# A change to a kernel

A Trainium2 kernel in raw Bass. Each change is traced through the code before it is run; then its result is given, and at the end why.

## The inputs

From the reference program:

~~~python
D_MODEL = 1024
BATCH = 1
SEQ = 256
DEPTH = 2
GRID_W = 64
N_META = 16
HEAD_DIM = 64
N_Q_HEADS = D_MODEL // HEAD_DIM
N_KV_HEADS = 4
GROUP = N_Q_HEADS // N_KV_HEADS
QKV_WIDTH = (N_Q_HEADS + 2 * N_KV_HEADS) * HEAD_DIM
Q_BLOCK = 128
ROPE_AXIS = HEAD_DIM // 2
ROPE_THETA = 10000.0
D_RNN = D_MODEL
N_RG_BLOCKS = 4
RG_BW = D_RNN // N_RG_BLOCKS
CONV_W = 4
CONV_LEFT = 2
RG_C = 8.0
D_FF = 2816
N_ATTN = (DEPTH + 1) // 2
N_REC = DEPTH // 2
NORM_EPS = 1e-6
kernel_name = "hybrid_gqa_rglru_macaron_encoder"
_drawn_inputs = setup_inputs
def setup_inputs(seed: int = 0) -> dict:
    key = jax.random.key(seed)
    ks = jax.random.split(key, 20)
    nrm = lambda k, shape, fan_in: jax.random.normal(k, shape, jnp.float32) * (fan_in ** -0.5)
    a0 = jax.random.uniform(ks[14], (N_REC, 2, D_RNN), jnp.float32, 0.9, 0.999)
    return {
        "x": jax.random.normal(ks[0], (BATCH, SEQ, D_MODEL), jnp.float32),
        "meta_tokens": jax.random.normal(ks[1], (N_META, D_MODEL), jnp.float32),
        "norm_gains": 1.0 + 0.05 * jax.random.normal(ks[2], (DEPTH, 6, D_MODEL), jnp.float32),
        "ffn_w_in": nrm(ks[3], (DEPTH, 2, D_MODEL, 2 * D_FF), D_MODEL),
        "ffn_w_out": nrm(ks[4], (DEPTH, 2, D_FF, D_MODEL), D_FF),
        "attn_w_qkv": nrm(ks[5], (N_ATTN, D_MODEL, QKV_WIDTH), D_MODEL),
        "attn_q_gain": 1.0 + 0.05 * jax.random.normal(ks[6], (N_ATTN, HEAD_DIM), jnp.float32),
        "attn_k_gain": 1.0 + 0.05 * jax.random.normal(ks[7], (N_ATTN, HEAD_DIM), jnp.float32),
        "attn_w_o": nrm(ks[8], (N_ATTN, N_Q_HEADS * HEAD_DIM, D_MODEL), N_Q_HEADS * HEAD_DIM),
        "rec_w_in": nrm(ks[9], (N_REC, D_MODEL, 2 * D_RNN), D_MODEL),
        "rec_conv_w": nrm(ks[10], (N_REC, CONV_W, D_RNN), CONV_W),
        "rec_conv_b": 0.01 * jax.random.normal(ks[11], (N_REC, D_RNN), jnp.float32),
        "rec_gate_w": nrm(ks[12], (N_REC, 2, 2, N_RG_BLOCKS, RG_BW, RG_BW), RG_BW),
        "rec_gate_b": 0.01 * jax.random.normal(ks[13], (N_REC, 2, 2, D_RNN), jnp.float32),
        "rec_lambda": jnp.log(a0) - jnp.log1p(-a0),
        "rec_w_out": nrm(ks[15], (N_REC, D_RNN, D_MODEL), D_RNN),
    }
def setup_inputs(seed=0):
    import zlib
    import numpy as np
    out = dict(_drawn_inputs(seed))
    spreads = {}
    factors = {'rec_conv_b': 4.296, 'rec_gate_b': 34.252}
    for name, (base, spread) in spreads.items():
        noise = np.random.default_rng([zlib.crc32(name.encode()), seed]).standard_normal(out[name].shape)
        drawn = base * np.exp(spread * noise) if base else spread * noise
        out[name] = __import__('jax').numpy.asarray(drawn.astype(out[name].dtype))
    for name, factor in factors.items():
        out[name] = (out[name] * factor).astype(out[name].dtype)
    return out
~~~

## The kernel

This version passes the check below. Parts that the changes do not touch are left out, as marked.

~~~python
from contextlib import ExitStack
import numpy as np
import concourse.bass as bass
from concourse import mybir
ALU = mybir.AluOpType
ACT = mybir.ActivationFunctionType
F32 = mybir.dt.float32
F32R = mybir.dt.float32r
AX_X = mybir.AxisListType.X
P = 128
D = 1024
KC = D // P
SEQ = 256
META = 16
L = SEQ + META
FF = 2816
FC = FF // P
HD = 64
NKV = 4
GROUP = 4
QT_N = D // P
KT_N = NKV * HD // P
QKT = KT_N + QT_N
# ... lines 24 to 28 left out
EPS = 1e-6
# ... lines 30 to 33 left out
KT = 96
KTOK = [0, KT, L - KT]
OVERLAP = 2 * KT - KTOK[2]
FFN_IN_UNITS = FC
FFN_OUT_UNITS = 4 * len(OUT_K)
FFN_UNITS = FFN_IN_UNITS + FFN_OUT_UNITS
U_QKV = FFN_UNITS
U_WO = U_QKV + 6
U_FFN = [0, U_WO + 4, U_WO + 4 + FFN_UNITS, 0]
# ... lines 43 to 52 left out
C_ID, C_ONES, C_BONES, C_ROT, C_COS, C_SIN = 0, P, P + 1, P + 3, 2 * P + 3, 2 * P + 3 + L
# ... lines 54 to 56 left out
STEPS_S = 5
STEPS = NKV * STEPS_S
def first_tile(step):
    j, q = divmod(step, STEPS_S)
    return 9 * j + max(0, 2 * q - 1)
def turning():
    plan, last = [], {0: 0, 1: 0, 2: 0}
    for s in range(STEPS):
        j, q = divmod(s, STEPS_S)
        if q == 0:
            used = [(0, min(last, key=lambda b: last[b]))]
        else:
            banks = ((0, 1), (1, 2))[q % 2]
            used = sorted(enumerate(banks), key=lambda eb: last[eb[1]])
        plan.append([(e, b, last[b]) for e, b in used])
        for e, b in used:
            last[b] = s + 1
    return plan
TURN = turning()
def pair_of(step):
# ... lines 77 to 82 stand in the diff
    half = HD // 2
    for m in range(P):
        if m % HD < half:
            c[m + half, C_ROT + m] = -1.0
        else:
            c[m - half, C_ROT + m] = 1.0
    for half_tile in range(2):
        c[half_tile * HD:(half_tile + 1) * HD, C_BONES + half_tile] = 1.0 / HD
# ... lines 91 to 102 left out
def build(nc, x, meta, gains, ffn_in, ffn_out, w_qkv, q_gain, k_gain, w_o, rec_in, conv_w, conv_b,
          gate_w, gate_b, lam, rec_out, consts, out):
    ctx = ExitStack()
    with ctx:
        def sb(name, shape, dt=F32):
            return ctx.enter_context(nc.sbuf_tensor(name, shape, dt))
        def sem(name):
            return ctx.enter_context(nc.semaphore(name))
        h = sb("h", [P, KC, L])
        xh, xl = sb("xh", [P, KC, L], F32R), sb("xl", [P, KC, L], F32R)
        raw = sb("raw", [P, WEIGHT_SLOTS, UNIT_TILES * P])
        wh = sb("wh", [P, WEIGHT_SLOTS, UNIT_TILES * P], F32R)
        wl = sb("wl", [P, WEIGHT_SLOTS, UNIT_TILES * P], F32R)
        mg = sb("mg", [P, KC, L])
        cst = sb("cst", [P, C_N])
        vec_a = sb("vec_a", [P, 96])
        vec_h = sb("vec_h", [P, 96])
        vec_b = sb("vec_b", [P, VB])
        tmp = sb("tmp", [P, 8, L])
        pad = sb("pad", [P, 2, L + 4])
        sqb = sb("sqb", [P, 2, L])
        sqh = sb("sqh", [P, 2, L])
        acc = sb("acc", [P, L])
        hacc = sb("hacc", [P, L])
        r = sb("r", [P, L])
        rc_pre = sb("rc_pre", [KT, 3])
        rc_post = sb("rc_post", [KT, 3])
# ... lines 130 to 136 stand in the diff
        c8 = sb("c8", [P, 2, KC])
        qg = sb("qg", [P, 2])
        nmax = sb("nmax", [P, NKV * 9])
        rsum = sb("rsum", [P, NKV * 9])
        rinv = sb("rinv", [P, NKV * 9])
        prow = sb("prow", [P, 4, L])
        with nc.sbuf_tensor("ah", [P, FC, L], F32R) as ah, nc.sbuf_tensor("al", [P, FC, L], F32R) as al:
            pass
        with nc.sbuf_tensor("tok_in", [P, 3, D], F32) as tok_in, nc.sbuf_tensor("vrow", [96, 2, P], F32) as vrow:
            pass
        with nc.sbuf_tensor("qt", [P, QT_N, L], F32) as qt, nc.sbuf_tensor("kd", [P, NKV, L], F32) as kd, \
                nc.sbuf_tensor("vt", [KT, 3, NKV * HD], F32) as vt, nc.sbuf_tensor("pt", [KT, 2, 3, GROUP, L], F32) as pt:
            pass
        with nc.sbuf_tensor("xch", [P, 2, 2, L], F32R) as xch, nc.sbuf_tensor("xcl", [P, 2, 2, L], F32R) as xcl, \
                nc.sbuf_tensor("xc", [P, 2, 2, L], F32) as xc, nc.sbuf_tensor("gr", [P, 2, 2, 2, L], F32) as gr, \
                nc.sbuf_tensor("gi", [P, 2, 2, 2, L], F32) as gi, nc.sbuf_tensor("gw", [P, 2, 2, 2, L], F32) as gw, \
                nc.sbuf_tensor("gm", [P, 2, 2, 2, L], F32) as gm:
            pass
        ctx.enter_context(nc.sbuf_tensor("region", [P, 2 * FC * L], F32))
        with nc.psum_tensor("score_odd", [P, 2, 512], F32) as score_odd, nc.psum_tensor("flipped", [P, 3, 512], F32) as flipped, \
                nc.psum_tensor("weighed", [P, 512], F32) as weighed, nc.psum_tensor("score_even", [P, 2, 512], F32) as score_even:
            pass
        bank = [ctx.enter_context(nc.psum_tensor(f"bank{i}", [P, 512], F32)) for i in range(8)]
        SUM_POST, SUM_PRE = bank[6], bank[7]
        SC = 384
        QSUM, ROTB, QSCALE = bank[5], bank[3], bank[4]
        SCORE = (score_even, score_odd)
        ident = cst[:, C_ID:C_ID + P]
        rotm = cst[:, C_ROT:C_ROT + P]
        head_mean_w = cst[:, C_BONES:C_BONES + 2]
        mean_w = cst[:, C_ONES:C_ONES + 1]
        cos = cst[:, C_COS:C_COS + L]
        sin = cst[:, C_SIN:C_SIN + L]
        qp, qs, qn, qc = tmp[:, 0:2, :], tmp[:, 2:4, :], tmp[:, 4:6, :], tmp[:, 6:8, :]
        gp, sl, up, aa = qp, qs, qn, qc
        ys = tmp
        h_tok, y_tok = (v[:, :, :].rearrange("p c l -> p (c l)")[:, 0:2 * D].rearrange("p (t c) -> p t c", t=2) for v in (mg, tmp))
        last_gain = prow[:, :, :].rearrange("p c l -> p (c l)")[:, 0:D]
        junk = pad[:, :, :].rearrange("p c l -> p (c l)")[:, 0:D // 2]
        s_in, s_vec = sem("gains_landed"), sem("vectors_landed")
        table_loaded, warm_set = sem("table_loaded"), sem("warm_set")
        s_rope = sem("rotary_tables_landed")
        s_xin = sem("tokens_landed")
        landed = [sem(f"landed{i}") for i in range(WEIGHT_SLOTS)]
        wh_ready, w_ready, out_unit_used = sem("wh_ready"), sem("w_ready"), sem("out_unit_used")
        vecs_t, x_trans = sem("vecs_transposed"), sem("x_transposed")
        lam_a, lam_v = sem("lambda_act"), sem("lambda_dve")
        h_ready, xh_ready, x_ready = sem("h_ready"), sem("xh_ready"), sem("x_ready")
        hsq_ready, hacc_step, pre_sum, pre_root, rc_ready, r_spread, r_ready = (sem(n) for n in (
            "hsq_ready", "hacc_step", "pre_sum", "pre_root", "rc_ready", "r_spread", "r_ready"))
        gu_done, gate_scaled, silu_done, up_scaled, a_full, ah_ready, a_ready = (sem(n) for n in (
            "gu_done", "gate_scaled", "silu_done", "up_scaled", "a_full", "ah_ready", "a_ready"))
        proj_done, sq_ready, mg_ready, acc_step, post_sum, post_root, rt_ready, rt_spread, mg_scaled = (sem(n) for n in (
            "proj_done", "sq_ready", "mg_ready", "acc_step", "post_sum", "post_root", "rt_ready", "rt_spread", "mg_scaled"))
        qk_done, q_squared, q_gained, q_sum, q_step, q_root, q_rot, q_cos, q_sin, q_roped, q_spread, q_final = (sem(n) for n in (
            "qk_done", "q_squared", "q_gained", "q_sum", "q_step", "q_root", "q_rot", "q_cos", "q_sin", "q_roped", "q_spread", "q_final"))
        v_done, rsq_ready, v_ready, k_dup = (sem(n) for n in ("v_done", "rsq_ready", "v_ready", "k_dup"))
        s_done, nmax_ready, p_exp, p_inv, p_norm, t_done, pt_ready, pv_done, oh_ready, o_ready = (sem(n) for n in (
            "s_done", "nmax_ready", "p_exp", "p_inv", "p_norm", "t_done", "pt_ready", "pv_done", "oh_ready", "o_ready"))
        xr_done, pad_zero, xr_scaled, conv_step, xch_ready, xcl_ready = (sem(n) for n in (
            "xr_done", "pad_zero", "xr_scaled", "conv_step", "xch_ready", "xcl_ready"))
        g_done, sig_done, exp_done, tanh_done, rec_step, root_done, ix_done, b_done, scan_done, ysum_done = (sem(n) for n in (
            "g_done", "sig_done", "exp_done", "tanh_done", "rec_step", "root_done", "ix_done", "b_done", "scan_done", "ysum_done"))
        e_done, e_scaled, gelu_done, y_full, yh_ready, y_ready = (sem(n) for n in (
            "e_done", "e_scaled", "gelu_done", "y_full", "yh_ready", "y_ready"))
        s_out, s_gain = sem("out_stored"), sem("last_gain_landed")
        h_turned, h_turned_copied = sem("h_turned"), sem("h_turned_copied")
        last_unit_used, y_done, y_squared, y_sum, y_root, y_gained = (sem(n) for n in (
# ... lines 205 to 210 stand in the diff
        for u in range(UNITS):
            gates = U_REC <= u < U_ROUT and REC_ORDER[u - U_REC][0] == "g"
            count[u % WEIGHT_SLOTS] += 64 if gates else 16
            landed_at.append(count[u % WEIGHT_SLOTS])
        def slot(u):
            return u % WEIGHT_SLOTS
# ... lines 217 to 238 left out
        def _(sp):
# ... lines 240 to 244 left out
            def ffn(n):
# ... lines 246 to 262 left out
                with sp.Fori(0, 4) as it:
                    k0 = 0
                    for j, kn in enumerate(OUT_K):
                        load(u0 + FFN_IN_UNITS + j, it, kn, vout[:, k0:k0 + kn, bass.ds(256 * it, 256)])
                        k0 += kn
            def last_out(vout):
                sp.wait_ge(pv_done, 2 * NKV)
                sp.wait_ge(xr_done, KC)
                sp.dma_start(last_gain, gains[1, 5:6, :].broadcast_to([P, D])).then_inc(s_gain, 16)
                for half in range(2):
                    for j, kn in enumerate(LAST_K):
# ... lines 274 to 277 left out
            def vectors():
# ... lines 279 to 282 left out
                for row, gain in ((V_QG, q_gain), (V_KG, k_gain)):
                    sp.dma_start(vrow[row:row + 1, 1, :].rearrange("a (n p) -> a n p", n=2),
                                 gain.rearrange("(a b p) -> a b p", a=1, b=1).broadcast_to([1, 2, HD])).then_inc(s_vec, 16)
# ... lines 286 to 291 left out
            for j, c0 in enumerate((1024, 1280, 0, 256, 512, 768)):
                load(U_QKV + j, 0, KC, v[:, :, c0:c0 + 256])
            v = w_o.rearrange("(k p) c -> p k c", p=P)
            for j in range(4):
                load(U_WO + j, 0, KC, v[:, :, 256 * j:256 * j + 256])
# ... lines 297 to 299 left out
            for j, what in enumerate(REC_ORDER):
# ... lines 301 to 320 left out
        def _(pe):
# ... lines 322 to 373 left out
            def spread_r(n):
                pe.wait_ge(rc_ready, n + 1)
                spread(SUM_PRE, rc_pre).then_inc(r_spread, 1)
            def ffn(n):
# ... lines 378 to 381 left out
                for step in ([tiles[0] + tiles[1]] if n else tiles[1:]):
                    for k in range(KC):
                        if k == 0 and n == 0:
                            pe.wait_ge(w_half, 2)
                        elif k == (0 if n else 4):
                            pe.wait_ge(w_ready, step[-1][1] + 1)
# ... lines 388 to 430 left out
                def group(g, it, banks, check):
                    k0 = 0
                    for j, kn in enumerate(OUT_K):
                        pe.wait_ge(w_ready, v0 + 4 * g + j + 1 + WEIGHT_SLOTS * it)
                        for m in range(2):
# ... lines 436 to 445 left out
                            elif m == 1:
# ... lines 447 to 453 left out
            def mean_of_projection(pj):
                first = True
                for ready, value, squares in ((acc_step, ACC * pj + ACC, acc[:, :]),
                                              (sq_ready, 8 * pj + 7, sqb[:, 0, :]), (sq_ready, 8 * pj + 8, sqb[:, 1, :])):
                    pe.wait_ge(ready, value)
                    for c, a in enumerate(KTOK):
                        last = pe.matmul(SUM_POST[0:KT, SC + c:SC + c + 1], squares[:, a:a + KT], mean_w,
# ... lines 461 to 467 left out
            def projection(pj, u0, ready, step, part):
                t0 = PROJ_T0[pj]
                for g in range(4):
# ... lines 471 to 474 left out
                    for k, m in order:
                        if g == 3 and k == 0:
                            pe.wait_ge(mg_ready, 8 * pj + m + 1)
                        if g == 0 and m == 0:
                            if k == 4 and pj == 4:
                                keep_warm(56, bank[6])
                            pe.wait_ge(ready, k // step + 1)
# ... lines 482 to 486 left out
            def turn_h(i):
                t, half = divmod(i, 2)
# ... lines 489 to 518 left out
            def attention():
                pe.wait_ge(w_ready, U_QKV + 2)
                for k in range(KC):
                    values = [(bank[2 + c][0:KT, 0:NKV * HD], a) for c, a in enumerate(KTOK)]
                    wv_h, wv_l = (v[:, slot(U_QKV + 1), k * 256:(k + 1) * 256] for v in (wh, wl))
                    chunk([(bank[m][:, 0:L], U_QKV, 2 * k + m) for m in range(KT_N)], k, 1, 0, (xh, wv_h, wv_l, values), qk_done)
                    for dst, a in values:
# ... lines 526 to 537 stand in the diff
                    if t:
                        pe.wait_ge(q_sin, t)
                    pe.matmul(ROTB[:, 0:L], rotm, qp[:, t % 2, :], start=True, stop=True).then_inc(q_rot, 1)
                def spread_scale(t):
                    pe.wait_ge(q_step, 3 * t + 3)
                    if t:
                        pe.wait_ge(q_final, t)
                    spread(QSCALE, hs[:, t].rearrange("p c g -> p (c g)"), 2).then_inc(q_spread, 1)
                def scores(s):
                    j, q = divmod(s, STEPS_S)
                    if s >= 2:
# ... lines 549 to 555 stand in the diff
                                             kd[o:o + HD, j, :], start=True, stop=True)
                    else:
                        j, i, half = pair_of(s)
                        for e in range(2):
                            o = HD * e
                            last = pe.matmul(dst[:, e, 0:L], qt[o:o + HD, 2 * j + i, P * half:P * half + P],
                                             kd[o:o + HD, j, :], start=True, stop=True)
                    last.then_inc(s_done, 1)
                def turn(s):
                    for i, (e, b, placed) in enumerate(TURN[s]):
                        if placed:
                            pe.wait_ge(pt_ready, placed)
                        pe.wait_ge(p_norm, first_tile(s) + i + 1)
                        for c, k0 in enumerate(KTOK):
                            last = pe.transpose(flipped[0:KT, b, P * c:P * c + P], prow[:, 2 * (s % 2) + e, k0:k0 + KT], ident)
                        last.then_inc(t_done, 1)
                def weigh(s):
# ... lines 573 to 577 left out
                    for c in range(3):
                        for e in range(2):
                            last = pe.matmul(weighed[HD * e:HD * e + HD, cols], vt[:, c, HD * j:HD * j + HD],
                                             pt[:, j % 2, c, 2 * i + e, cols], start=c == 0, stop=c == 2, skip_group_check=True)
                    if half:
                        last.then_inc(pv_done, 1)
                pe.wait_ge(s_rope, 16)
                for t in range(KT_N, QKT):
                    if t % 2 == 0:
                        pe.wait_ge(w_ready, U_QKV + 2 + (t - KT_N) // 2 + 1)
                    pe.wait_ge(q_gained, t - 1)
# ... lines 589 to 619 stand in the diff
                    if s >= 1 and (s - 1) % STEPS_S:
                        weigh(s - 1)
                begin_wo(6, 7)
                weigh(STEPS - 1)
            def begin_wo(k0, k1):
                pe.wait_ge(w_ready, U_WO + 1)
                if k0 == 0:
                    pe.wait_ge(p_exp, first_tile(STEPS - 1))
                for k in range(k0, k1):
                    pe.wait_ge(o_ready, k + 1)
                    for m in range(2):
                        product(bank[PROJ_BANKS[1][0][m]][:, 0:L], U_WO, 2 * k + m, xh[:, k, :], xl[:, k, :], k == 0, False)
            def recurrent():
# ... lines 633 to 641 left out
                for j, what in enumerate(REC_ORDER[2:], 2):
# ... lines 643 to 672 left out
            for _ in range(WARM):
                pe.matmul(bank[0][:, 0:P], pad[:, 0, 0:P], pad[:, 0, 0:P], start=True, stop=True)
            pe.wait_ge(s_in, 16)
            pe.wait_ge(s_xin, 64)
            for c in range(KC):
                if c >= 4:
                    pe.wait_ge(h_ready, c - 3)
                for t, (a, n) in enumerate(TOK):
# ... lines 681 to 688 left out
            projection(1, U_WO, o_ready, 1, lambda high, c: (xh if high else xl)[:, c, :])
# ... lines 690 to 697 left out
        def _(act):
# ... lines 699 to 703 left out
            def x_high(n, c):
# ... lines 705 to 707 left out
                act.activation(xh[:, c, t0:L], h[:, c, t0:L], ACT.Copy, scale=vec_a[:, g:g + 1]).then_inc(xh_ready, 1)
# ... lines 709 to 717 left out
            def root_of_h(n):
                act.wait_ge(pre_sum, n + 1)
                act.activation(rc_pre[:, :], SUM_PRE[0:KT, SC:SC + 3], ACT.Sqrt, bias=EPS).then_inc(pre_root, 1)
            def square_tile(pj, m, b, it=0):
# ... lines 722 to 727 left out
                if isinstance(it, int):
                    act.activation(mg[:, m, t0:L], bank[b][:, t0:L], ACT.Copy, scale=gains_of[:, g:g + 1]).then_inc(mg_ready, 1)
                else:
                    act.activation(mg[:, bass.ds(2 * it + m, 1), t0:L].rearrange("p a l -> p (a l)"), bank[b][:, t0:L],
                                   ACT.Copy, scale=gains_of[:, bass.ds(2 * it + g, 1)]).then_inc(mg_ready, 1)
            def root_of_projection(pj):
                act.wait_ge(post_sum, pj + 1)
                act.activation(rc_post[:, :], SUM_POST[0:KT, SC:SC + 3], ACT.Sqrt, bias=EPS).then_inc(post_root, 1)
# ... lines 736 to 741 left out
            def lambda_exponents():
# ... lines 743 to 745 left out
                act.activation(small[:, 1, :], small[:, 0, :], ACT.Exp, scale=-1.0).then_inc(lam_a, 1)
            def ffn(n, after):
# ... lines 748 to 805 left out
                def next_unit(g, j, it, freed):
                    if g < 3:
                        high(u0 + FFN_IN_UNITS + 4 * g + j + 4, it, OUT_K[j], freed)
                    elif after:
# ... lines 810 to 812 left out
                load_table(ACT.Sqrt)
# ... lines 814 to 818 left out
            def copy_h(i):
                t, half = divmod(i, 2)
                act.wait_ge(h_turned, i + 1)
                act.activation(h_tok[:, t, 512 * half:512 * half + 512], bank[6][:, :], ACT.Copy).then_inc(h_turned_copied, 1)
            def last_out():
                load_table(ACT.Sqrt)
# ... lines 825 to 836 left out
                for t in range(2):
# ... lines 838 to 840 left out
                    act.activation(yrt[:, t, 1:2], ysq[:, t, 1:2], ACT.Sqrt, scale=4.0 / D, bias=yrt[:, t, 0:1]).then_inc(y_root, 1)
# ... lines 842 to 848 left out
            def attention():
                def squared(t):
                    act.wait_ge(qk_done, t + 1)
                    if t >= 2:
                        act.wait_ge(q_sum, t - 1)
                    act.activation(qs[:, t % 2, :], bank[t % 2][:, 0:L], ACT.Square).then_inc(q_squared, 1)
                    if t >= 2:
                        act.wait_ge(q_rot, t - 1)
                        act.wait_ge(q_cos, t - 1)
                    g = 1 if t < KT_N else 0
# ... lines 859 to 874 stand in the diff
                        high(U_QKV + 2 + (t - KT_N) // 2 + 4, 0)
# ... lines 876 to 886 stand in the diff
                    act.wait_ge(t_done, first_tile(s + 1))
                    if q == 0:
                        if j >= 2:
                            act.wait_ge(pv_done, 2 * j - 2)
                        src = flipped[0:KT, TURN[s][0][1], 0:3 * P].rearrange("p (c g q) -> p c g q", c=3, g=GROUP)[:, :, :, 16:32]
                        act.activation(pt[:, j % 2, :, :, 2 * P:L], src, ACT.Copy).then_inc(pt_ready, 1)
                    else:
                        j, i, half = pair_of(s)
                        b0, b1 = sorted(b for e, b, placed in TURN[s])
                        src = flipped[0:KT, b0:b1 + 1, 0:3 * P].rearrange("p g (c q) -> p g c q", c=3)
# ... lines 897 to 903 left out
                high(U_WO + 3, 0)
                load_table(ACT.Sqrt)
            def recurrent():
# ... lines 907 to 917 left out
                def gates(n, d):
                    for o in range(8 * n + 4 * d, 8 * n + 4 * d + 4):
# ... lines 920 to 925 left out
                        act.activation(dst, GATE_BANKS[o % 4][:, 0:L], ACT.Sigmoid, bias=vec_b[:, v:v + 1]).then_inc(sig_done, 1)
                def exponents(n, d):
                    act.wait_ge(sig_done, 8 * n + 4 * d + 4)
                    for i in range(2):
                        act.activation(gw[:, n % 2, d, i, :], gr[:, n % 2, d, i, :], ACT.Exp,
                                       scale=c8[:, d, 2 * n + i:2 * n + i + 1]).then_inc(exp_done, 1)
                def tangents(n, d):
                    act.wait_ge(exp_done, 4 * n + 2 * d + 2)
                    for i in range(2):
                        act.activation(gr[:, n % 2, d, i, :], gr[:, n % 2, d, i, :], ACT.Tanh,
                                       scale=c4[:, d, 2 * n + i:2 * n + i + 1]).then_inc(tanh_done, 1)
                def input_scale(n, d):
                    act.wait_ge(rec_step, 6 * n + 3 * d + 2)
                    act.activation(gw[:, n % 2, d], gw[:, n % 2, d], ACT.Sqrt, scale=-1.0).then_inc(root_done, 1)
# ... lines 940 to 967 left out
                load_table(ACT.Sqrt)
# ... lines 969 to 992 left out
                load_table(ACT.Sqrt)
# ... lines 994 to 1047 left out
        def _(dve):
            def low(u, it, kn=KC):
                dve.wait_ge(wh_ready, u + 1 + WEIGHT_SLOTS * it)
                w = raw[:, slot(u), 0:kn * 256]
                dve.tensor_tensor(wl[:, slot(u), 0:kn * 256], w, wh[:, slot(u), 0:kn * 256].bitcast(F32), ALU.subtract).then_inc(w_ready, 1)
# ... lines 1053 to 1058 left out
            def rc_of_h(n):
                dve.wait_ge(pre_root, n + 1)
                dve.reciprocal(rc_pre[:, :], rc_pre[:, :]).then_inc(rc_ready, 1)
            def r_of_h(n):
                rc_of_h(n)
                dve.wait_ge(r_spread, n + 1 if n == 0 else n)
                dve.tensor_copy(r[:, :], SUM_PRE[:, 0:L]).then_inc(r_ready, 1)
                dve.wait_ge(r_ready, n + 1 if n == 0 else n)
            def add_squares(pj, m, it=0):
# ... lines 1068 to 1070 left out
                dve.tensor_tensor(acc[:, t0:L], acc[:, t0:L], sqb[:, m % 2, t0:L], ALU.add).then_inc(acc_step, 1)
            def clear_sum():
                dve.memset(acc[:, :], 0.0).then_inc(acc_step, 2)
            def residual(pj):
                n, t0 = pj + 1, PROJ_T0[pj]
                dve.wait_ge(post_root, pj + 1)
                dve.reciprocal(rc_post[:, :], rc_post[:, :]).then_inc(rt_ready, 1)
                dve.wait_ge(mg_ready, 8 * pj + 8)
                dve.wait_ge(rt_spread, pj + 1)
                def scale(c):
                    dve.tensor_tensor(mg[:, c, t0:L], mg[:, c, t0:L], SUM_POST[:, t0:L], ALU.mult).then_inc(mg_scaled, 1)
                def add(c):
                    dve.wait_ge(mg_scaled, 8 * pj + c + 1)
                    dve.tensor_tensor(h[:, c, t0:L], h[:, c, t0:L], mg[:, c, t0:L], ALU.add).then_inc(h_ready, 1)
                for c in range(KC):
                    scale(c)
                    add(c)
# ... lines 1088 to 1090 left out
            def ffn(n, after):
# ... lines 1092 to 1120 left out
                def pair(p, it=0):
# ... lines 1122 to 1125 left out
                    for j in range(2):
                        out_unit = 2 * p + j + 4 - FFN_IN_UNITS
                        low(u0 + 2 * p + j + 4, it, OUT_K[out_unit] if out_unit >= 0 and n < 3 else KC)
                scaled(0)
                scaled(1)
                low(u0 + 4, 0)
# ... lines 1132 to 1135 left out
                low(u0 + 5, 0)
# ... lines 1137 to 1146 left out
                def next_unit(g, j, it):
                    if g < 3:
                        low(u0 + FFN_IN_UNITS + 4 * g + j + 4, it, OUT_K[j])
                    elif after:
                        low(u0 + FFN_UNITS + j, 0)
# ... lines 1152 to 1166 left out
            def last_out():
# ... lines 1168 to 1172 left out
                for i in range(6):
                    low(U_LAST + 4 + i, 0)
                for t in range(2):
                    dve.wait_ge(y_squared, t + 1)
                    dve.tensor_scalar(yrt[:, t, 0:1], ysq[:, t, 0:1], 4.0 / D, 4.0 * EPS, ALU.mult, ALU.add).then_inc(y_sum, 1)
                    gained(0, t)
                low(U_LAST + 10, 0)
                low(U_LAST + 11, 0, 2 * LAST_K[-1])
                dve.wait_ge(h_turned_copied, 4)
                for t in range(2):
                    gained(1, t)
                    dve.wait_ge(y_root, t + 1)
                    dve.reciprocal(yrt[:, t, 1:2], yrt[:, t, 1:2]).then_inc(y_factor, 1)
                    dve.wait_ge(y_factor, t + 1)
                    for half in range(2):
                        cols = slice(512 * half, 512 * half + 512)
                        dve.wait_ge(y_gained, 2 + t + 1)
                        dve.scalar_tensor_tensor(h_tok[:, t, cols], y_tok[:, t, cols], yrt[:, t, 1:2], h_tok[:, t, cols],
                                                 ALU.mult, ALU.add).then_inc(out_ready[t], 1)
            def projection(pj, u0):
                for g in range(4):
                    if g < 3:
                        add_squares(pj, 2 * g)
                        add_squares(pj, 2 * g + 1)
                        low(u0 + g + 4, 0)
                residual(pj)
# ... lines 1199 to 1212 stand in the diff
                        dve.wait_ge(q_roped, t - 1)
                    dve.tensor_tensor(pad[:, t % 2, 0:L], ROTB[:, 0:L], sin, ALU.mult).then_inc(q_sin, 1)
# ... lines 1215 to 1225 stand in the diff
                dve.wait_ge(v_done, 1)
                for c in range(3):
# ... lines 1228 to 1250 stand in the diff
                    dve.reciprocal(rinv[:, a:a + n], rsum[:, a:a + n]).then_inc(p_inv, 1)
                    dve.wait_ge(p_inv, s + 1)
                    for e, b, placed in TURN[s]:
                        v = prow[:, 2 * (s % 2) + e, :]
                        dve.tensor_scalar(v, v, rinv[:, a + e:a + e + 1], None, ALU.mult).then_inc(p_norm, 1)
                def out_split(pair):
                    dve.wait_ge(pv_done, pair + 1)
                    dve.tensor_copy(xh[:, pair, :], weighed[:, 0:L]).then_inc(oh_ready, 1)
# ... lines 1259 to 1269 stand in the diff
                        j, i, half = pair_of(s - 2)
                        if half:
# ... lines 1272 to 1277 stand in the diff
                def x_scaled(n):
                    for i in range(2):
                        m = 2 * n + i
                        dve.wait_ge(xr_done, m + 1)
                        if n:
                            dve.wait_ge(conv_step, 2 * CONVW * n)
                        dve.tensor_tensor(pad[:, i, CONVL:CONVL + L], REC_BANKS["x%d" % n][i][:, 0:L], r[:, :], ALU.mult).then_inc(xr_scaled, 1)
# ... lines 1285 to 1289 left out
                def split_next(what):
                    low(U_REC + REC_ORDER.index(what) + WEIGHT_SLOTS, 0)
                def conv(n):
# ... lines 1293 to 1295 left out
                    for tap in range(CONVW):
                        for i in range(2):
                            m = 2 * n + i
                            v = V_CONVW + tap * KC + m
                            if tap == 0:
                                dve.tensor_scalar(xc[:, n % 2, i, :], pad[:, i, 0:L], vec_b[:, v:v + 1],
                                                  vec_b[:, V_CONVB + m:V_CONVB + m + 1], ALU.mult, ALU.add).then_inc(conv_step, 1)
                            else:
                                dve.wait_ge(conv_step, 2 * (CONVW * n + tap) + i - 1)
                                dve.scalar_tensor_tensor(xc[:, n % 2, i, :], pad[:, i, tap:tap + L], vec_b[:, v:v + 1], xc[:, n % 2, i, :],
                                                         ALU.mult, ALU.add).then_inc(conv_step, 1)
                flat = "p m l -> p (m l)"
                def decay(n, d):
# ... lines 1309 to 1312 left out
                    dve.scalar_tensor_tensor(fm, fw, 1.0, fr, ALU.add, ALU.mult).then_inc(rec_step, 1)
                    dve.wait_ge(rec_step, 6 * n + 3 * d + 1)
                    dve.scalar_tensor_tensor(fw, fm, 2.0, fm, ALU.subtract, ALU.mult).then_inc(rec_step, 1)
                    dve.tensor_scalar(fr, fm, -1.0, 1.0, ALU.mult, ALU.add).then_inc(rec_step, 1)
                def scans(n, d):
                    if (n, d) != (NB - 1, 1):
                        dve.wait_ge(b_done, 2 * n + d + 1)
                    for i in range(2):
# ... lines 1321 to 1323 left out
                        dve.tensor_tensor_scan(o_, a_, b_, 0.0, ALU.mult, ALU.add).then_inc(scan_done, 1)
# ... lines 1325 to 1331 left out
                low(U_REC + 3, 0)
# ... lines 1333 to 1360 left out
                low(U_ROUT, 0)
# ... lines 1362 to 1379 left out
                dve.tensor_tensor(ys[:, s, :], gm[:, last % 2, 0], gm[:, last % 2, 1], ALU.add).then_inc(ysum_done, 1)
# ... lines 1381 to 1389 left out
            def softplus():
# ... lines 1391 to 1397 left out
                link(dve.tensor_scalar(w, e, 2.0, None, ALU.add))
                link(dve.reciprocal(w, w))
# ... lines 1400 to 1402 left out
                for k in (13, 11, 9, 7, 5, 3):
                    link(dve.scalar_tensor_tensor(p, p, 1.0 / k, zz, ALU.add, ALU.mult))
                link(dve.scalar_tensor_tensor(p, p, 1.0, z, ALU.add, ALU.mult))
                link(dve.tensor_scalar(m0, vec_b[:, V_LAM:V_QG], -1.0, 0.0, ALU.mult, ALU.max))
                link(dve.scalar_tensor_tensor(m0, p, 2.0, m0, ALU.mult, ALU.add))
                link(dve.tensor_scalar(c4[:, :, :].rearrange("p d c -> p (d c)"), m0, 4.0, None, ALU.mult))
                link(dve.tensor_scalar(c8[:, :, :].rearrange("p d c -> p (d c)"), m0, -8.0, None, ALU.mult))
                link(dve.tensor_scalar(qg[:, 0:1], vec_b[:, V_QG:V_QG + 1], HD ** -0.5, None, ALU.mult))
# ... lines 1411 to 1413 left out
            dve.memset(pad[:, :, :], 0.0).then_inc(pad_zero, 1)
# ... lines 1415 to 1433 left out
                low_x(0, c)
            low_half(1, 0)
            low_half(1, 1)
            dve.tensor_scalar(vec_h[:, :], vec_a[:, :], 0.5, None, ALU.mult).then_inc(vec_ready, 1)
            low(2, 0)
# ... lines 1439 to 1445 stand in the diff
            clear_sum()
            ffn(1, True)
            low(U_FFN[1] + FFN_UNITS + 3, 0)
            clear_sum()
            ffn(2, True)
            clear_sum()
            dve.memset(pad[:, :, 0:CONVL], 0.0).then_inc(pad_zero, 1)
            dve.memset(pad[:, :, CONVL + L:], 0.0).then_inc(pad_zero, 1)
            recurrent()
            projection(4, U_ROUT)
            low(U_ROUT + 3 + 4, 0)
            clear_sum()
            ffn(3, False)
        @block.gpsimd
        def _(pool):
            def sum_squares(n):
# ... lines 1462 to 1467 stand in the diff
                        pool.tensor_copy(hacc[:, t0:L], sqh[:, 0, t0:L]).then_inc(hacc_step, 1)
                    else:
                        pool.wait_ge(hacc_step, 8 * n + c)
                        pool.tensor_tensor(hacc[:, t0:L], hacc[:, t0:L], sqh[:, c % 2, t0:L], ALU.add).then_inc(hacc_step, 1)
            def rotary():
                def times_cos(t):
                    pool.wait_ge(q_gained, t + 1)
                    if t >= 2:
                        pool.wait_ge(q_roped, t - 1)
                    pool.tensor_tensor(qc[:, t % 2, :], qp[:, t % 2, :], cos, ALU.mult).then_inc(q_cos, 1)
# ... lines 1478 to 1490 stand in the diff
                    roped(t)
            def recurrent():
                def conv_low(n):
                    for i in range(2):
                        pool.wait_ge(xch_ready, 2 * n + i + 1)
# ... lines 1496 to 1506 left out
                def y_sum(n):
                    pool.wait_ge(scan_done, 4 * n + 4)
                    pool.tensor_tensor(ys[:, 2 * n:2 * n + 2, :], gm[:, n % 2, 0], gm[:, n % 2, 1], ALU.add).then_inc(ysum_done, 1)
# ... lines 1510 to 1565 left out
~~~

## The check

Each version is built for the chip and then run in the instruction-level simulator with its race detector on. The run must end, and the outputs must be finite and agree with the reference within bounds. A version can fail by a data race, a semaphore race, a deadlock, NaN or inf, wrong values, a read of memory that it has not written, or a refusal by the build. The simulator fills memory that was never written with NaN and refuses most reads of bytes that still belong to an earlier tile. The race detector takes semaphore waits and drains, with what follows from them, as order. Queue order serves between TensorE's matmuls and transposes, except in the row-tile case below; on another engine it does not order a compute instruction's write after an earlier compute instruction's read, whatever the distance. It also counts as data races, when nothing orders them, two engines on one PSUM bank and 32-partition quadrant, reads included; two matmuls from different row tiles of one tiling mode into one bank and quadrant; and two Pool instructions in which different Q7 cores both read or both write the same 16 partitions, the cores being counted from each operand's start partition. A wait on an engine's compute instruction covers its earlier compute instructions. Most reads of SBUF or PSUM bytes last written under another tensor's name are refused, padding included.

## Change 1, to the kernel above

~~~diff
--- before.py
+++ after.py
@@ -77,6 +77,15 @@
     j, q = divmod(step, STEPS_S)
     i, half = divmod(q - 1, 2)
     return j, i, half
+def factor_columns(t):
+    tile = t - KT_N
+    return 9 * (tile // 2) + 4 * (tile % 2), 4 + tile % 2
+def factor_column(a):
+    j, i = divmod(a, 9)
+    return 9 * j + (i - 1) % 9
+def last_factor(step):
+    j, q = divmod(step, STEPS_S)
+    return 3 * (KT_N + 2 * j + (1 if q in (0, 3, 4) else 0)) + 3
 def shape_constants():
     c = np.zeros((P, C_N), np.float32)
     c[:, C_ID:C_ID + P] = np.eye(P)
@@ -130,7 +139,10 @@
         rsq = sb("rsq", [KT, 3])
         ysq = sb("ysq", [P, 2, 2])
         yrt = sb("yrt", [P, 2, 2])
-        hs = sb("hs", [KT, QKT, 3, 2])
+        hs = sb("hs", [KT, KT_N, 3, 2])
+        hq = sb("hq", [P, NKV * 9])
+        rc_q, rsq_q = sb("rc_q", [P, 5]), sb("rsq_q", [P, 5])
+        shift = sb("shift", [P, NKV * 9])
         warm = sb("warm", [1, 2])
         small = sb("small", [P, 8, 16])
         c4 = sb("c4", [P, 2, KC])
@@ -205,6 +217,7 @@
             "last_unit_used", "y_done", "y_squared", "y_sum", "y_root", "y_gained"))
         y_factor, out_ready = sem("y_factor"), [sem("out_ready0"), sem("out_ready1")]
         vec_ready = sem("vec_ready")
+        norm_q_sum, norm_q_root, norm_q_ready, shift_ready = (sem(n) for n in ("norm_q_sum", "norm_q_root", "norm_q_ready", "shift_ready"))
         last_b_done = sem("last_b_done")
         s_vin, wh_half, w_half = (sem(n) for n in ("norm_gains_landed", "wh_half", "w_half"))
         landed_at, count = [], [0] * WEIGHT_SLOTS
@@ -526,12 +539,26 @@
                         last = pe.matmul(dst, xl[:, k, a:a + KT], wv_h, start=False, stop=k == KC - 1)
                 last.then_inc(v_done, 1)
                 mean_of_h(1)
+                def norm_for_queries():
+                    dst = SUM_PRE[:, SC + 3:SC + 8]
+                    for half in range(2):
+                        pe.matmul(dst[:, 2 * half:2 * half + 2], hacc[:, P * half:P * half + P], mean_w.broadcast_to([P, 2]), start=True, stop=True)
+                    for g in range(GROUP):
+                        last = pe.matmul(dst[32 * g:32 * g + 32, 4:5], hacc[:, L - 32:L], mean_w, start=True, stop=True)
+                    last.then_inc(norm_q_sum, 1)
                 def head_means(t):
                     pe.wait_ge(q_squared, t + 1)
                     if t:
                         pe.wait_ge(q_step, 3 * t - 2)
-                    for c, a in enumerate(KTOK):
-                        last = pe.matmul(QSUM[0:KT, 2 * c:2 * c + 2], qs[:, t % 2, a:a + KT], head_mean_w, start=True, stop=True)
+                    if t < KT_N:
+                        for c, a in enumerate(KTOK):
+                            last = pe.matmul(QSUM[0:KT, 2 * c:2 * c + 2], qs[:, t % 2, a:a + KT], head_mean_w, start=True, stop=True)
+                    else:
+                        for half in range(2):
+                            pe.matmul(QSUM[:, 2 * half:2 * half + 2], qs[:, t % 2, P * half:P * half + P], head_mean_w, start=True, stop=True)
+                        for e in range(2):
+                            o = HD * (t % 2) + 32 * e
+                            last = pe.matmul(QSUM[o:o + 32, 4:5], qs[:, t % 2, L - 32:L], head_mean_w[:, e:e + 1], start=True, stop=True)
                     last.then_inc(q_sum, 1)
                 def rotate(t):
                     pe.wait_ge(q_gained, t + 1)
@@ -549,7 +576,7 @@
                         pe.wait_ge(p_exp, first_tile(s - 1))
                     dst = SCORE[s % 2]
                     if q == 0:
-                        pe.wait_ge(q_final, KT_N + 2 * j + 2)
+                        pe.wait_ge(q_roped, KT_N + 2 * j + 2)
                         for g in range(GROUP):
                             o = HD * (g % 2)
                             last = pe.matmul(dst[32 * g:32 * g + 32, 0, 0:L], qt[o:o + HD, 2 * j + g // 2, L - 32:L],
@@ -589,31 +616,39 @@
                     for k in range(KC):
                         last = product(bank[t % 2][:, 0:L], U_QKV + 2 + (t - KT_N) // 2, 2 * k + t % 2,
                                        xh[:, k, :], xl[:, k, :], k == 0, k == KC - 1)
-                        if t == KT_N and k == 1:
+                        if k == KC - 1:
+                            last.then_inc(qk_done, 1)
+                        if (t, k) == (KT_N, 1):
+                            norm_for_queries()
+                        if (t, k) == (KT_N, 5):
+                            head_means(0)
                             pe.wait_ge(v_ready, 3)
-                            head_means(0)
                             rotate(0)
-                        if k == 3:
+                        if (t, k) == (KT_N, 7):
+                            head_means(1)
+                        if (t, k) == (KT_N + 1, 0):
+                            rotate(1)
+                        if (t, k) == (KT_N + 1, 3):
+                            spread_scale(0)
+                        if (t, k) == (KT_N + 1, 7):
+                            spread_scale(1)
+                        if t > KT_N and k == (5 if t == KT_N + 1 else 3):
                             head_means(t - 1)
                             rotate(t - 1)
                         if t == QKT - 1 and k == 5:
                             pe.wait_ge(k_dup, 32)
                             scores(0)
-                    last.then_inc(qk_done, 1)
-                    if t == KT_N:
-                        spread_scale(0)
-                    spread_scale(t - 1)
                 head_means(QKT - 1)
                 rotate(QKT - 1)
                 pe.wait_ge(q_gained, QKT)
                 scores(1)
-                spread_scale(QKT - 1)
                 pe.wait_ge(v_ready, 4)
                 for s in range(STEPS):
                     if s + 2 < STEPS:
                         scores(s + 2)
                     if s == 0:
-                        pe.wait_ge(q_final, QKT)
+                        pe.wait_ge(q_step, 3 * QKT - 2)
+                        pe.wait_ge(q_sin, QKT)
                     if s >= STEPS - 2:
                         begin_wo(3 * (s - STEPS + 2), 3 * (s - STEPS + 2) + 3)
                     turn(s)
@@ -859,16 +894,24 @@
                     act.activation(qp[:, t % 2, :], bank[t % 2][:, 0:L], ACT.Copy, scale=qg[:, g:g + 1]).then_inc(q_gained, 1)
                 def root(t):
                     act.wait_ge(q_step, 3 * t + 1)
-                    v = hs[:, t].rearrange("p c g -> p (c g)")
+                    if t < KT_N:
+                        v = hs[:, t].rearrange("p c g -> p (c g)")
+                    else:
+                        a, n = factor_columns(t)
+                        v = hq[:, a:a + n]
                     act.activation(v, v, ACT.Sqrt, bias=EPS).then_inc(q_root, 1)
                 squared(0)
                 squared(1)
                 root_of_h(1)
                 act.wait_ge(v_done, 1)
                 high(U_QKV + 4, 0)
+                act.wait_ge(norm_q_sum, 1)
+                act.activation(rc_q[:, :], SUM_PRE[:, SC + 3:SC + 8], ACT.Sqrt, bias=EPS).then_inc(norm_q_root, 1)
+                root(0)
+                root(1)
+                squared(KT_N)
                 high(U_QKV + 5, 0)
-                root(0)
-                for t in range(KT_N, QKT):
+                for t in range(KT_N + 1, QKT):
                     root(t - 1)
                     squared(t)
                     if t % 2 and t < QKT - 1:
@@ -876,11 +919,12 @@
                 root(QKT - 1)
                 load_table(ACT.Exp)
                 def exponents(s):
-                    act.wait_ge(nmax_ready, s + 1)
+                    act.wait_ge(shift_ready, s + 1)
                     if s >= 2:
                         act.wait_ge(t_done, first_tile(s - 1))
                     for e, a in enumerate(range(first_tile(s), first_tile(s + 1))):
-                        act.activation(prow[:, 2 * (s % 2) + e, :], SCORE[s % 2][:, e, 0:L], ACT.Exp, bias=nmax[:, a:a + 1],
+                        act.activation(prow[:, 2 * (s % 2) + e, :], SCORE[s % 2][:, e, 0:L], ACT.Exp,
+                                       scale=hq[:, factor_column(a):factor_column(a) + 1], bias=shift[:, a:a + 1],
                                        accum_out=rsum[:, a:a + 1]).then_inc(p_exp, 1)
                 def place(s):
                     j, q = divmod(s, STEPS_S)
@@ -1199,14 +1243,24 @@
             def attention():
                 def head_root_in(t):
                     dve.wait_ge(q_sum, t + 1)
-                    dve.tensor_tensor(hs[:, t], QSUM[0:KT, 0:6].rearrange("p (c g) -> p c g", g=2),
-                                      rsq[:, :].rearrange("p (c o) -> p c o", o=1).broadcast_to([KT, 3, 2]), ALU.mult).then_inc(q_step, 1)
+                    if t < KT_N:
+                        dve.tensor_tensor(hs[:, t], QSUM[0:KT, 0:6].rearrange("p (c g) -> p c g", g=2),
+                                          rsq[:, :].rearrange("p (c o) -> p c o", o=1).broadcast_to([KT, 3, 2]), ALU.mult).then_inc(q_step, 1)
+                    else:
+                        a, n = factor_columns(t)
+                        dve.tensor_tensor(hq[:, a:a + n], QSUM[:, 0:n], rsq_q[:, 0:n], ALU.mult).then_inc(q_step, 1)
                 def head_factor(t):
                     dve.wait_ge(q_root, t + 1)
-                    dve.reciprocal(hs[:, t], hs[:, t]).then_inc(q_step, 1)
-                    dve.wait_ge(q_step, 3 * t + 2)
-                    dve.tensor_tensor(hs[:, t], hs[:, t], rc_pre[:, :].rearrange("p (c o) -> p c o", o=1).broadcast_to([KT, 3, 2]),
-                                      ALU.mult).then_inc(q_step, 1)
+                    if t < KT_N:
+                        dve.reciprocal(hs[:, t], hs[:, t]).then_inc(q_step, 1)
+                        dve.wait_ge(q_step, 3 * t + 2)
+                        dve.tensor_tensor(hs[:, t], hs[:, t], rc_pre[:, :].rearrange("p (c o) -> p c o", o=1).broadcast_to([KT, 3, 2]),
+                                          ALU.mult).then_inc(q_step, 1)
+                    else:
+                        a, n = factor_columns(t)
+                        dve.reciprocal(hq[:, a:a + n], hq[:, a:a + n]).then_inc(q_step, 1)
+                        dve.wait_ge(q_step, 3 * t + 2)
+                        dve.tensor_tensor(hq[:, a:a + n], hq[:, a:a + n], rc_q[:, 0:n], ALU.mult).then_inc(q_step, 1)
                 def times_sin(t):
                     dve.wait_ge(q_rot, t + 1)
                     if t >= 2:
@@ -1215,11 +1269,8 @@
                 def final(t):
                     dve.wait_ge(q_roped, t + 1)
                     dve.wait_ge(q_spread, t + 1)
-                    if t < KT_N:
-                        dve.tensor_tensor(kd[:, 2 * t, :], qn[:, t % 2, :], QSCALE[:, 0:L], ALU.mult)
-                        dve.tensor_tensor(kd[:, 2 * t + 1, :], qn[:, t % 2, :], QSCALE[:, 0:L], ALU.mult).then_inc(q_final, 1)
-                    else:
-                        dve.tensor_tensor(qt[:, t - KT_N, :], qn[:, t % 2, :], QSCALE[:, 0:L], ALU.mult).then_inc(q_final, 1)
+                    dve.tensor_tensor(kd[:, 2 * t, :], qn[:, t, :], QSCALE[:, 0:L], ALU.mult)
+                    dve.tensor_tensor(kd[:, 2 * t + 1, :], qn[:, t, :], QSCALE[:, 0:L], ALU.mult).then_inc(q_final, 1)
                 rc_of_h(1)
                 dve.wait_ge(rc_ready, 2)
                 dve.tensor_tensor(rsq[:, :], rc_pre[:, :], rc_pre[:, :], ALU.mult).then_inc(rsq_ready, 1)
@@ -1228,23 +1279,39 @@
                     dve.tensor_scalar(vt[:, c, :], bank[2 + c][0:KT, 0:NKV * HD], rc_pre[:, c:c + 1], None, ALU.mult).then_inc(v_ready, 1)
                 dve.wait_ge(v_ready, 3)
                 dve.memset(vt[0:OVERLAP, 2, :], 0.0).then_inc(v_ready, 1)
+                dve.wait_ge(norm_q_root, 1)
+                dve.reciprocal(rc_q[:, :], rc_q[:, :]).then_inc(norm_q_ready, 1)
+                dve.wait_ge(norm_q_ready, 1)
+                dve.tensor_tensor(rsq_q[:, :], rc_q[:, :], rc_q[:, :], ALU.mult).then_inc(norm_q_ready, 1)
                 dve.wait_ge(rsq_ready, 1)
-                for t in range(KT_N, QKT):
-                    for u in (0, 1) if t == KT_N else (t - 1,):
-                        head_root_in(u)
-                        times_sin(u)
-                        head_factor(u)
-                    if t < KT_N + 3:
+                for t in range(KT_N):
+                    head_root_in(t)
+                    times_sin(t)
+                    head_factor(t)
+                final(0)
+                dve.wait_ge(norm_q_ready, 2)
+                for t in range(KT_N, QKT - 1):
+                    head_root_in(t)
+                    times_sin(t)
+                    head_factor(t)
+                    if t < KT_N + 4:
                         low(U_QKV + 4 + t - KT_N, 0)
-                    elif t % 2 and t < QKT - 1:
-                        low(U_QKV + 2 + (t - KT_N) // 2 + 4, 0)
                     if t == KT_N:
-                        final(0)
-                    final(t - 1)
+                        final(1)
+                    if t == KT_N + 4:
+                        clear_sum()
+                    if t == QKT - 3:
+                        low(U_WO + 2, 0)
                 def maximum(s):
                     a, n = first_tile(s), first_tile(s + 1) - first_tile(s)
                     dve.wait_ge(s_done, s + 1)
                     dve.tensor_reduce(nmax[:, a:a + n], SCORE[s % 2][:, 0:n, 0:L], AX_X, ALU.max, negate=True).then_inc(nmax_ready, 1)
+                def shifted(s):
+                    a, n = first_tile(s), first_tile(s + 1) - first_tile(s)
+                    dve.wait_ge(nmax_ready, s + 1)
+                    dve.wait_ge(q_step, last_factor(s))
+                    f = factor_column(a)
+                    dve.tensor_tensor(shift[:, a:a + n], nmax[:, a:a + n], hq[:, f:f + n], ALU.mult).then_inc(shift_ready, 1)
                 def normalise(s):
                     a, n = first_tile(s), first_tile(s + 1) - first_tile(s)
                     dve.wait_ge(p_exp, a + n)
@@ -1259,11 +1326,12 @@
                     dve.wait_ge(oh_ready, pair + 1)
                     dve.tensor_tensor(xl[:, pair, :], weighed[:, 0:L], xh[:, pair, :].bitcast(F32), ALU.subtract).then_inc(o_ready, 1)
                 maximum(0)
+                shifted(0)
                 head_root_in(QKT - 1)
                 times_sin(QKT - 1)
                 head_factor(QKT - 1)
                 maximum(1)
-                final(QKT - 1)
+                shifted(1)
                 for s in range(STEPS):
                     normalise(s)
                     if s >= 2 and (s - 2) % STEPS_S:
@@ -1272,6 +1340,7 @@
                             out_split(2 * j + i)
                     if s + 2 < STEPS:
                         maximum(s + 2)
+                        shifted(s + 2)
                 out_split(2 * NKV - 1)
                 low(U_WO + 3, 0)
             def recurrent():
@@ -1439,7 +1508,6 @@
             low(3, 0)
             ffn(0, True)
             low(U_FFN[0] + FFN_UNITS + 3, 0)
-            clear_sum()
             attention()
             projection(1, U_WO)
             low(U_WO + 3 + 4, 0)
@@ -1462,6 +1530,8 @@
                 t0 = PROJ_T0[n - 1] if n else 0
                 if n:
                     pool.wait_ge(pre_sum, n)
+                if n == 2:
+                    pool.wait_ge(norm_q_sum, 1)
                 for c in range(KC):
                     pool.wait_ge(hsq_ready, 8 * n + c + 1)
                     if c == 0:
@@ -1478,13 +1548,12 @@
                 def roped(t):
                     pool.wait_ge(q_sin, t + 1)
                     pool.wait_ge(q_cos, t + 1)
-                    if t >= 2:
-                        pool.wait_ge(q_final, t - 1)
-                    pool.tensor_tensor(qn[:, t % 2, :], qc[:, t % 2, :], pad[:, t % 2, 0:L], ALU.add).then_inc(q_roped, 1)
+                    dst = qn[:, t, :] if t < KT_N else qt[:, t - KT_N, :]
+                    pool.tensor_tensor(dst, qc[:, t % 2, :], pad[:, t % 2, 0:L], ALU.add).then_inc(q_roped, 1)
                 pool.wait_ge(s_rope, 16)
                 for t in range(QKT):
                     times_cos(t)
-                    if t == KT_N:
+                    if t == KT_N + 3:
                         pool.wait_ge(q_final, KT_N)
                         pool.dma_start(kd[HD:P, 0:NKV:2, :], kd[0:HD, 0:NKV:2, :]).then_inc(k_dup, 16)
                         pool.dma_start(kd[0:HD, 1:NKV:2, :], kd[HD:P, 1:NKV:2, :]).then_inc(k_dup, 16)
~~~

### Trace

1. The diff in order.
   - New helpers: `factor_columns`, `factor_column`, `last_factor`.
   - SBUF: `hs` shrinks to the two key tiles; new `hq [P,36]`, `rc_q`, `rsq_q [P,5]`, `shift [P,36]`.
   - New semaphores: `norm_q_sum`, `norm_q_root`, `norm_q_ready`, `shift_ready`.
   - PE: `norm_for_queries` writes `SUM_PRE` (bank 7) columns 387 to 391. `head_means` has a query layout in QSUM (bank 5). `scores` waits on `q_roped` for its queries. The t/k schedule, `spread_scale` calls and first turn waits change.
   - ACT: `root` works on `hq` for queries. There is a new root of bank 7 into `rc_q`, a new order of early work, and `exponents` gains a scale pointer and `shift`.
   - DVE: query factors go into `hq`, `final` serves keys only, `shifted` is new, `clear_sum` and `low(U_WO + 2)` move.
   - Pool: `sum_squares(2)` waits `norm_q_sum`; `roped` writes queries to `qt`; the key copies move to t = 5.

2. Column algebra. KT_N = 2, QKT = 10. t=2 gives (0,4), t=3 gives (4,5), t=9 gives (31,5). QSUM columns 0,1 are half 0 with heads e=0,1; columns 2,3 are half 1. Step q=1 has a = 9j+1 and `factor_column` gives 9j, q=2 gives 9j+2, q=3 gives 9j+4, q=4 gives 9j+6. For q=0, (0-1)%9 = 8 gives 9j+8, the tail. These match `pair_of`.

3. Tail column. The even tile writes QSUM partitions 0 to 63 of column 4, the odd one 64 to 127, and only the odd tile's factor reads five columns. The scores of q=0 put head g at 32g, tile 2j + g//2, half g%2, which is the same order. All 128 partitions are written by t=3, before the read. Start partition 96 for a 32-row output is a legal column tile.

4. Arithmetic. hq = rc / sqrt(mean * rc² + EPS), the factor that once multiplied the query. It is positive, so `nmax * hq` is the negated maximum of scaled scores, and `Exp(scale*x + shift)` equals the earlier exponent. `last_factor(0)` = 3*(2+1)+3 = 12, the third step of t=3; for s=19 it is 3*9+3 = 30, reached after `head_factor(9)`, while `shifted(0)` before it needs only 12. Values hold.

5. Is the new write of bank 7 ordered after the older read of it? PE runs `mean_of_h(1)`, the producer behind `pre_sum` = 2. ACT then runs `act.wait_ge(pre_sum, n + 1)` and `act.activation(rc_pre[:, :], SUM_PRE[0:KT, SC:SC + 3], ACT.Sqrt, ...)`, reading bank 7, partitions 0 to 95. PE goes on to t=2 and, after the products of k=1, calls `norm_for_queries()`, which writes `SUM_PRE[:, SC + 3:SC + 8]`: the same bank, all four quadrants. Columns differ, but the Trainium skill's PSUM page has TensorE writes collide with ScalarE reads at disjoint columns of one bank and quadrant.

6. Waits on PE between those two points: `pe.wait_ge(s_rope, 16)`, a load of the rotary tables; `pe.wait_ge(w_ready, U_QKV + 3)`; `pe.wait_ge(q_gained, 1)`. Does any of them imply that the read finished? `q_gained` = 1 comes from `squared(0)`, and ACT runs `squared(0)`, `squared(1)`, `root_of_h(1)` in that order. So the value 1 is two calls earlier than the read. Even 2 would come before it.

7. Does the weight wait help? On DVE `low(U_FFN[0] + FFN_UNITS + 3, 0)` is unit U_QKV+3 and precedes `attention()`. Unit U_QKV+2 is split earlier, by `low(u0 + FFN_UNITS + j, 0)`. Attention's own lows begin at U_QKV+4. `w_ready` therefore reaches U_QKV+3 before DVE enters `rc_of_h(1)`, whose `pre_root` wait is the one that follows the read. The rotary load depends on no printed result of `root_of_h(1)`; its issuing line is left out.

8. What ordered it before? Formerly nothing wrote bank 7 here. PE's `pe.wait_ge(v_ready, 3)` at k=1, which descends from `rc_ready` and so from `pre_root`, now stands at k=5, after the new matmuls. `norm_for_queries` has no wait in its body, and the `product` calls of k=0,1 write bank 0 with no printed wait. The pair is unordered: a PE write against an ACT read on bank 7, quadrants 0 to 2. PE can also run ahead while ACT is still on `squared(1)`, so the overlap is real in time: 2 k-steps of products against a Square, a gained copy and the small root.

9. The second read of bank 7, `rc_q`, waits `norm_q_sum` 1. The later writer is `scores(2)` to banks 6 and 7. PE reaches it after `q_gained` 10, and ACT's `rc_q` read precedes `squared(9)`. That one closes. `hacc` is read by the new matmuls and overwritten by `sum_squares(2)`, which waits `norm_q_sum`.

10. Deadlock check on the early schedule. `rotate(0)` needs `v_ready` 3, which needs `rc_pre` only. DVE then waits `norm_q_root`, whose source matmuls stand at k=1, ahead of that. ACT's `root(1)` needs `q_step` 4, after `times_sin(0)` and `root(0)`. `head_means(1)` at k=7 needs `q_step` 1. `rotate(1)` at (3,0) lets `head_factor(1)` reach 6. `spread_scale(0)` at (3,3) feeds `final(0)`; `spread_scale(1)` at (3,7) needs `q_final` 1, given by it. DVE reaches `head_root_in(2)` after `final(0)`, and `head_means(2)` at (3,5) needs only `q_step` 4. `final(1)` follows tile 2's steps, whose `rotate(2)` is issued at (3,5). No cycle.

11. Removed waits. `roped` drops `q_final`; key tiles now own qn slots 0 and 1 once each, and queries go straight to `qt`. `turn(0)` uses banks 2 to 4: `q_sin` 10 follows all reads of ROTB and, by DVE order, `final(1)`'s of QSCALE. `q_step` 28 covers QSUM for `weighed`. `kd` copies wait `q_final` 2. These stay ordered.

12. Weighing. The layout, values and waits otherwise hold, with no cycle seen. The one fault is the bank 7 pair of steps 5 to 8, which needs no unusual schedule to be unordered for a detector that goes by semaphores. Only an omitted line inside `product` or the rotary load's gating could change that. The forecast is a data race on PSUM bank 7 between `norm_for_queries` and the square root of `root_of_h(1)`.

Verdict before the run: it fails with a data race (chance of passing: 14 in 100).

### Result

The version failed with a data race.

~~~text
PsumBankConflict: PSUM bank conflict (core 0): Activation READ(bank7) and the earlier PE WRITE(bank7) both use PSUM bank 7, partitions 0-31, and nothing orders them: the earlier instruction is PE instruction #1790 and engine Activation is only synchronized with PE instructions through #1782.
Prior Instruction I-1955 :  PE Matmult out=[dt.float32@bank7_set+389:[[512, 128], [1, 2]]] in=[dt.float32@cst_set+128:[[803, 128], [0, 2]], dt.float32@hacc_set+128:[[272, 128], [1, 128]]] start_tensor_calc=True stop_tensor_calc=True tile_size=(128, 128) tile_position=(0, 0) 
Current Instruction I-7732 : ACT Activation wait:S[pre_sum]>=2 out=[dt.float32@rc_pre_set:[[3, 96], [1, 3]]] in=[dt.float32@bank7_set+384:[[512, 96], [1, 3]], 0.000001, 1, 0] func=ActivationFunctionType.Sqrt  update:S[pre_root]++1
~~~

## Trying a fix

Steps 5 to 8 found it. The PE write at bank7 column 389 is the `half` = 1 matmul of `norm_for_queries`; the ACT read at 384 is `root_of_h(1)`, synchronised only through PE #1782 by `pre_sum`. PE needs `pre_root` 2 before its first new matmul.

~~~diff
--- before.py
+++ after.py
@@ -541,4 +541,5 @@
                 mean_of_h(1)
                 def norm_for_queries():
+                    pe.wait_ge(pre_root, 2)
                     dst = SUM_PRE[:, SC + 3:SC + 8]
                     for half in range(2):
~~~

`pre_root` reaches 2 when the square root has read bank 7, so all the new matmuls follow that read. ACT needs only `qk_done` 2 and `pre_sum` 2 to get there, both issued by PE earlier, so no cycle arises. The next increment, for `root_of_h(2)`, comes from the same engine after the counted ones. The remaining risk is a second fault hidden in the new schedule, such as bank 5 or the `qt` writes; the printed waits appear to cover both. Chance of passing: 85 in 100.

The patched version passed the check.

The run confirms that the wait on `pre_root` 2 closes the pair on bank 7, and the new schedule and factor layout around it passed too; the patched version was not run on a chip. The patch cures the fault. After the products of k=1, PE now goes no further until the square root of `root_of_h(1)` has finished. A call of `norm_for_queries` placed after `pe.wait_ge(v_ready, 3)` at k=5 would follow the same read; it was not run.

## Why change 1 failed

The rule comes from the check's text and the PSUM page: two engines on one bank and 32-partition quadrant must be ordered, even at disjoint columns. Before the change PE had no write to bank 7 at this point, so the read by `root_of_h(1)` needed no order against one.

On a chip nothing arbitrates: the page records error 1004, and mostly wrong data for a read that collides, so harm is possible whenever the two accesses overlap (not run).

The trace in hindsight. The verdict before the run was right, and by the true cause; steps 5 to 8 decided it. Step 11 is false where it says "`turn(0)` uses banks 2 to 4": `TURN[0]` picks flipped bank 0 alone, which is bank 2, and turn(1) takes banks 3 and 4. The waits placed before turn(0) still cover them. The recounted numbers 12, 30, 28 and 31 hold. Step 12's doubt over omitted lines in `product` and the rotary load is settled by the message, which finds no order. Step 10 says "only" twice where a printed wait is left out: `v_ready` 3 also needs `v_done` 1, and `head_means(2)` also needs `q_squared` 3; the passing run met no deadlock over them. The patched version keeps the factor layout and the turn waits, and its pass bears out their values and order under the checker. Step 8's words that the overlap is real in time go beyond the message, which reports only that nothing orders the pair.

To carry over. When a change adds a matmul into spare columns of a PSUM bank and 32-partition quadrant that another engine also reads, find what orders the two. It may be a wait on TensorE that follows the read's completion and stands before the new matmul, not a few instructions after it, or a wait on the reader that follows the matmul.
